# A change to a kernel

A Trainium2 kernel in raw Bass. Each change is traced through the code before it is run; then its result is given, and at the end why.

## The inputs

From the reference program:

~~~python
D_MODEL = 1024
BATCH = 1
SEQ = 512
DEPTH = 2
HEAD_DIM = 64
MLA_HEADS = 8
MLA_NOPE = 64
MLA_ROPE = 32
MLA_V = 64
MLA_Q_LORA = 384
MLA_KV_LORA = 256
ROPE_THETA = 10000.0
SWA_HEADS = 8
SWA_KV_HEADS = 2
SWA_WINDOW = 128
REL_BUCKETS = 32
REL_MAX_DIST = 128
FOX_HEADS = 16
D_FF = 4 * D_MODEL
D_PLE = 256
BLOCK_Q = 128
DN_ALPHA = (2 * DEPTH) ** 0.25
DN_BETA = (8 * DEPTH) ** -0.25
NORM_EPS = 1e-5
NEG_INF = -1e30
N_EVEN = (DEPTH + 1) // 2
N_ODD = DEPTH // 2
EVEN_SPLIT = (MLA_Q_LORA, MLA_KV_LORA, MLA_ROPE, SWA_HEADS * HEAD_DIM,
              SWA_KV_HEADS * HEAD_DIM, SWA_KV_HEADS * HEAD_DIM)
EVEN_IN = MLA_Q_LORA + MLA_KV_LORA + MLA_ROPE + (SWA_HEADS + 2 * SWA_KV_HEADS) * HEAD_DIM
EVEN_MIX = MLA_HEADS * MLA_V + SWA_HEADS * HEAD_DIM
ODD_SPLIT = (FOX_HEADS * HEAD_DIM, FOX_HEADS * HEAD_DIM, FOX_HEADS * HEAD_DIM, FOX_HEADS)
ODD_IN = 3 * FOX_HEADS * HEAD_DIM + FOX_HEADS
ODD_MIX = FOX_HEADS * HEAD_DIM
DEPTH_2 = 1
CHUNK = 64
HEAD_SIZE = 64
def setup_inputs(seed=0):
    out = dict(first_inputs(seed))
    for name, value in second_inputs(seed + 1).items():
        if name != "x":
            out[name + "_2"] = value
    return out
def setup_inputs(seed=0):
    import zlib
    import numpy as np
    out = dict(_drawn_inputs(seed))
    spreads = {}
    factors = {'rel_bias': 2.815,
     'ev_q_norm': 8.0,
     'ev_kv_norm': 8.0,
     'ev_sinks': 60.774,
     'ple_b_gate': 8.0,
     'b_gate_2': 3.838,
     'aaa_a0_2': 4.518,
     'k_k_2': 41.613,
     'k_a_2': 4.059,
     'ln_x_g_2': 4.556,
     'ln_x_b_2': 8.0,
     'conv_b_2': 5.172,
     'conv_ln_g_2': 3.585,
     'conv_ln_b_2': 8.0,
     'norm_ff_g_2': 3.524}
    for name, (base, spread) in spreads.items():
        noise = np.random.default_rng([zlib.crc32(name.encode()), seed]).standard_normal(out[name].shape)
        drawn = base * np.exp(spread * noise) if base else spread * noise
        out[name] = __import__('jax').numpy.asarray(drawn.astype(out[name].dtype))
    for name, factor in factors.items():
        out[name] = (out[name] * factor).astype(out[name].dtype)
    return out
~~~

## The kernel

This version passes the check below. Parts that the changes do not touch are left out, as marked.

~~~python
from contextlib import ExitStack
import numpy as np
import concourse.bass as bass
from concourse import mybir
F32 = mybir.dt.float32
F32R = mybir.dt.float32r
ALU = mybir.AluOpType
ACT = mybir.ActivationFunctionType
AX = mybir.AxisListType.X
P = 128
T = 512
D = 1024
NC = D // P
NB = T // P
SLOTS = 4
ALPHA = 4 ** 0.25
# ... lines 17 to 20 left out
class Idx:
    def __init__(self, turn, k):
        self.turn, self.k = turn, k
    def __add__(self, n):
        return Idx(self.turn, self.k + n)
    @property
    def v(self):
        return self.turn * 4 + self.k
    def over4(self):
        return self.turn + self.k // 4
    def over2(self):
        return self.turn * 2 + self.k // 2
class Walk:
    def __init__(self):
        self.p = 0
        self.g = 0
        self.mid = 0
        self.od = 0
        self.op = 0
        self.h = 0
        self.norm = 0
        self.nsq = 0
        self.u = 0
# ... lines 44 to 49 stand in the diff
        full -= 1
    if full >= 2:
        with eng.Fori(0, full) as t:
            for k in range(4):
                body(Idx(t, k))
    else:
        full = 0
    for j in range(4 * full, n):
        body(Idx(0, j))
# ... lines 59 to 61 left out
for _n, _c in (("q_norm", 3), ("kv_norm", 2), ("ln1_g", 16), ("ln1_b", 16), ("ln2_g", 16), ("ln2_b", 16),
# ... lines 63 to 70 left out
class Chain:
    def __init__(self, eng, sem):
        self.eng, self.sem, self.n, self.turn, self.per = eng, sem, 0, 0, 0
    def link(self, ins):
        self.n += 1
        ins.then_inc(self.sem, 1)
        self.eng.wait_ge(self.sem, self.turn * self.per + self.n)
# ... lines 78 to 95 left out
def build(nc, A, n_panels, b2_start):
    ctx = ExitStack()
    with ctx:
        def sb(name, shape, dt=F32, at=ctx):
            return at.enter_context(nc.sbuf_tensor("sb_" + name, shape, dt))
        def sem(name):
            return ctx.enter_context(nc.semaphore(name))
        raw = sb("raw", [P, SLOTS, D])
        wh = sb("wh", [P, SLOTS, D], F32R)
        wl = sb("wl", [P, SLOTS, D], F32R)
        x = sb("x", [P, NC, T])
        bh = [sb(f"bh{i}", [P, NC, T], F32R) for i in range(2)]
        bl = [sb(f"bl{i}", [P, NC, T], F32R) for i in range(2)]
        par = sb("par", [P, NPAR])
        ident = sb("ident", [P, P])
        ones = sb("ones", [P, P])
        mask = sb("mask", [P, P])
        t2 = sb("t2", [P, 2, T])
        sq = sb("sq", [P, 2, T])
        eps = sb("eps", [P, 4])
        w4 = sb("w4", [P, 4 * T])
        s1, s1c, sd, rs = (w4[:, i * T:(i + 1) * T] for i in range(4))
        psum = ctx.enter_context(nc.psum_tensor("banks", [P, 8, T], F32))
        def pcol(name, c=0):
            o = PAR[name][0]
            if isinstance(c, Idx):
                c = c.v
            return par[:, o + c:o + c + 1] if isinstance(c, int) else par[:, bass.ds(c + o, 1)]
# ... lines 124 to 126 left out
            pj = sb("pj", [P, NC, T], F32, part)
# ... lines 128 to 147 left out
                bias = sb("bias", [P, 8, 2 * P], F32, swa)
# ... lines 149 to 189 left out
        hi_ready, lo_ready = sem("hi_ready"), sem("lo_ready")
        panel_done, mid_done = sem("panel_done"), sem("mid_done")
        bank_free = [sem("bank0_free"), sem("bank1_free")]
        opnd_dve, opnd_pool = sem("opnd_dve"), sem("opnd_pool")
# ... lines 194 to 198 left out
        s1_ready, mu_done, d_ready, sq_ready, sq_used = (sem(n) for n in (
            "s1_ready", "mu_done", "d_ready", "sq_ready", "sq_used"))
        sd_ready, t_ready, nhi_ready = sem("sd_ready"), sem("t_ready"), sem("nhi_ready")
        pp_in, ph_ready, pl_ready, xn_ready, xnh_ready = (sem(n) for n in (
            "pp_in", "ph_ready", "pl_ready", "xn_ready", "xnh_ready"))
        s_ready, nm_ready, exp_done, rc_done, p_ready, pt_ready, pt_copied, o_ready, ohi_done = (sem(n) for n in (
            "s_ready", "nm_ready", "exp_done", "rc_done", "p_ready", "pt_ready", "pt_copied", "o_ready", "ohi_done"))
        qk_staged, v_staged, lat_sq, lat_ss, lat_sd, lat_t, lat_h, lat_l = (sem(n) for n in (
            "qk_staged", "v_staged", "lat_sq", "lat_ss", "lat_sd", "lat_t", "lat_h", "lat_l"))
        snk_ready, snk_done, brow_ps, brow_out, bias_in, fox_a, fox_b, const_set = (sem(n) for n in (
            "snk_ready", "snk_done", "brow_ps", "brow_out", "bias_in", "fox_a", "fox_b", "const_set"))
        brow_mm, fsel_in, qs_zero = sem("brow_mm"), sem("fsel_in"), sem("qs_zero")
        scaled, wk_in, wk_set, lora_h, lora_l, m_done, mrg_h, cw_in, yz, ysg = (sem(n) for n in (
            "scaled", "wk_in", "wk_set", "lora_h", "lora_l", "m_done", "mrg_h", "cw_in", "yz", "ysg"))
        lora_z, lora_t = sem("lora_z"), sem("lora_t")
        pair_pe, pair_act, pair_dve = sem("pair_pe"), sem("pair_act"), sem("pair_dve")
# ... lines 215 to 220 stand in the diff
        def span(kind, i):
            if kind == "swa":
                return (0, P, 0) if i == 0 else (P + 2 * P * (i - 1), 2 * P, i - 1)
            return P * (i * (i + 1) // 2), P * (i + 1), 0
        @block.sync
        def _(sp):
            for s in range(SLOTS):
                sp.dma_start(raw[:, s, :], A["w"][s]).then_inc(panel_in[s], 16)
                sp.dma_start(x[:, 2 * s:2 * s + 2, :], A["xT"][:, 2 * s:2 * s + 2, :]).then_inc(x_in[s], 16)
                if s == 0:
                    sp.dma_start(par[:, :], A["par"]).then_inc(par_in, 16)
                    sp.dma_start(ident[:, :], A["ident"]).then_inc(par_in, 16)
                    sp.dma_start(mask[:, :], A["mask"]).then_inc(par_in, 16)
            def load(q):
                s = q.k % SLOTS
                sp.wait_ge(lo_ready, (q + -3).v)
# ... lines 237 to 248 left out
        M_W, M_MM, M_P, M_TA, M_TW, M_X, M_Z, M_N = M_A, M_DG, M_R, M_B, M_K, M_BD, M_KD, M_AK
# ... lines 250 to 276 left out
        def bank(product):
# ... lines 278 to 312 left out
        def _(act):
            w = Walk()
            def split(q, forced=False):
                if isinstance(q.turn, int) and (q.v >= n_pan or (q.v == B2 + 2 and not forced)):
                    return
                s = q.k % SLOTS
                act.wait_ge(panel_in[s], q.over4() * 16 + 16)
                if q.k >= SLOTS:
                    act.wait_ge(panel_done, (q + -3).v)
                nc.scalar.copy(wh[:, s, :], raw[:, s, :]).then_inc(hi_ready, 1)
            def panels(n, body):
                p0, g0 = w.p, w.g
                def step(j):
                    split(j + (p0 + 3))
                    body(j, j + p0, (g0 + j.k) % 2)
                turns(act, n, step, w.p + n in (n_pan, B2))
                w.p += n
                w.g += n
            def up():
                u0 = w.u
                def body(j, p, b):
                    act.wait_ge(panel_done, (p + 1).v)
                    act.wait_ge(u_free, (j + (u0 + 1)).v)
                    nc.scalar.activation(sq[:, j.k % 2, :], psum[:, b, :], ACT.Relu).then_inc(bank_free[b], 1)
                panels(NC, body)
                w.u += NC
            def only_split(n):
                panels(n, lambda j, p, b: None)
            def squares(src, mean, chunks):
                for c in chunks:
                    n = w.nsq
                    if mean:
# ... lines 345 to 347 left out
                        act.wait_ge(sq_used, n - 1)
                    nc.scalar.activation(sq[:, c % 2, :], src[:, c, :], ACT.Square).then_inc(sq_ready, 1)
                    w.nsq += 1
            def root(mean):
# ... lines 352 to 357 stand in the diff
                squares(src, mean, range(NC))
                root(mean)
                if final:
# ... lines 361 to 393 stand in the diff
                    nc.scalar.activation(sq[:, 0, :], psum[:, b, :], ACT.Sigmoid,
                                         bias=pcol("ple_b", j + NC * layer)).then_inc(bank_free[b], 1)
                    act.wait_ge(xn_ready, (j + (x0 + 1)).v)
                    nc.scalar.copy(bh[1][:, j.v, :], x[:, j.v, :]).then_inc(xnh_ready, 1)
                panels(NC, body)
                w.ple += 1
            def attention(kind, units, chunk0):
                h0, g0 = w.h, w.g
                def exps(u, e, between=lambda: None):
                    n = u * 2 + (h0 + e)
                    for i in range(NB):
# ... lines 405 to 408 left out
                        nc.scalar.activation(pa[:, e, col:col + width], psum[:, 4 + i, 0:width], ACT.Exp,
                                             bias=nm[:, e, i:i + 1], accum_out=sm[:, e, i:i + 1]).then_inc(exp_done, 1)
# ... lines 411 to 422 left out
                def stage(u, e):
# ... lines 424 to 429 left out
                    last = nc.scalar.copy(qs[own, slot], qa[own, u, :])
                    if kind == "fox":
                        nc.scalar.copy(ks[own, slot], ka[own, u, :])
                        for a, dst in ((0, qs), (1, ks)):
                            k = u + (8 * a + (h0 - 16) // 2)
                            col = slice(k, k + 1) if isinstance(k, int) else bass.ds(k, 1)
                            last = nc.scalar.activation(dst[other, slot], fc[other, :], ACT.Identity,
                                                        scale=fsel[other, col], bias=fsel[other, 16 + a:17 + a])
                    last.then_inc(qk_staged, 1)
                def body(u):
# ... lines 440 to 533 left out
            act.dma_start(bias[:, :, :], bass.AP(scratch, P - 1, [[SWA_F - 1, P], [P * SWA_F, 8], [1, 2 * P]])).then_inc(bias_in, 16)
            for i in range(6):
                split(Idx(0, w.p + 3))
                b = w.g % 2
                if i == 0:
                    act.wait_ge(panel_done, w.p + 1)
                    nc.scalar.copy(ka[:, 0, :], psum[:, b, :]).then_inc(bank_free[b], 1)
                elif i == 1:
                    token_major(vs[:, :, :], b, w.p + 1)
                else:
                    act.wait_ge(panel_done, w.p + 1)
                    nc.scalar.activation(qa[:, i - 2, :], psum[:, b, :], ACT.Copy, scale=HEAD_SCALE).then_inc(bank_free[b], 1)
# ... lines 546 to 560 stand in the diff
            b = w.g % 2
            act.wait_ge(fsel_in, 32)
            act.wait_ge(panel_done, w.p + 1)
            nc.scalar.activation(ft[:, 0, :], psum[:, b, :], ACT.Identity, bias=fsel[:, 18:19]).then_inc(bank_free[b], 1)
# ... lines 565 to 569 left out
            nc.scalar.activation(ft[:, 2, :], ft[:, 1, :], ACT.Exp, scale=-1.0).then_inc(act_step, 1)
            act.wait_ge(act_step, 2)
            nc.scalar.activation(ft[:, 1, :], ft[:, 2, :], ACT.Ln, bias=1.0).then_inc(fox_a, 1)
            for grp in range(GROUPS):
                p0, g0 = w.p, w.g
                def queries(j, p, b):
                    act.wait_ge(panel_done, (p + 1).v)
                    nc.scalar.activation(qa[:, j.v, :], psum[:, b, :], ACT.Copy, scale=HEAD_SCALE).then_inc(bank_free[b], 1)
                act.wait_ge(qk_staged, 16 + 8 * grp)
                panels(4, queries)
                only_split(4)
                act.wait_ge(v_staged, 8 + 8 * grp)
                for i in range(2):
                    split(Idx(0, w.p + 3))
                    split(Idx(0, w.p + 4))
                    act.wait_ge(panel_done, w.p + 2)
                    for t in range(2):
                        b = w.g % 2
                        nc.scalar.copy(va[:, 2 * t:2 * t + 2, 2 * P * i:2 * P * (i + 1)],
                                       psum[:, b, :].rearrange("p (a n) -> p a n", a=2)).then_inc(bank_free[b], 1)
# ... lines 590 to 596 stand in the diff
            act.dma_start(wm[:, :, :], A["wm"]).then_inc(wk_in, 16)
            act.dma_start(o64[:, :], A["o64"]).then_inc(wk_in, 16)
            norm(x, False, ((xn_ready, 16),))
            act.wait_ge(scaled, 1)
            split(Idx(0, B2 + 2), forced=True)
            act.wait_ge(scaled, 2)
            for i, dst in enumerate((la, rn, zr, zv)):
                split(Idx(0, w.p + 3))
                b = w.g % 2
                act.wait_ge(panel_done, w.p + 1)
                if i >= 2:
                    act.wait_ge(wk_set, 1)
                nc.scalar.copy(dst, psum[:, b, :]).then_inc(bank_free[b], 1)
# ... lines 610 to 621 left out
            def pair(c):
                p0, g0, m0 = w.p, w.g, w.mid
# ... lines 624 to 697 left out
            g0 = w.g
            def sigmoid(j, p, b):
                if j.k % 2 == 0:
                    act.wait_ge(panel_done, (p + 1).v)
                    act.wait_ge(bank_free[1 - b], (j + (g0 - 3)).over2() + 1)
                    nc.scalar.activation(sq[:, j.k // 2, :], psum[:, b, :], ACT.Sigmoid,
                                         bias=pcol("b_gate", j.over4()) if j.k else 0.0).then_inc(bank_free[b], 1)
# ... lines 705 to 725 left out
            for part_name in MLP:
                if part_name[0] == "U":
                    up()
                else:
                    only_split(NC)
            norm(x, False, ((bank_free[w.g % 2], w.g // 2), (bank_free[1 - w.g % 2], (w.g + 1) // 2)), final=True)
        @block.vector
        def _(dve):
            w = Walk()
            chain = Chain(dve, dve_step)
            link = chain.link
            def panels(n, body, links=0):
                p0, g0 = w.p, w.g
                chain.turns(n, lambda j: body(j, j + p0, (g0 + j.k) % 2, j + g0), links)
                w.p += n
                w.g += n
# ... lines 742 to 758 stand in the diff
                    dve.wait_ge(bank_free[b], g.over2() + 1)
                    h = sq[:, j.k % 2, :]
                    nc.vector.tensor_tensor(bh[hb][:, j.v, :], h, h, ALU.mult)
                    nc.vector.tensor_tensor(t2[:, j.k % 2, :], h, h, ALU.mult).then_inc(u_free, 1)
                    dve.wait_ge(u_free, (j + (u0 + 3)).v)
                    nc.vector.tensor_tensor(bl[hb][:, j.v, :], t2[:, j.k % 2, :], bh[hb][:, j.v, :].bitcast(F32),
                                            ALU.subtract).then_inc(opnd_dve, 1)
# ... lines 766 to 771 stand in the diff
                for c in range(NC):
                    nc.vector.tensor_tensor(src[:, c, :], src[:, c, :], psum[:, 2, :], ALU.subtract).then_inc(d_ready, 1)
                dve.wait_ge(sd_ready, w.norm + 1)
                link(nc.vector.reciprocal(rs, sd))
                for c in range(NC):
                    nc.vector.scalar_tensor_tensor(src[:, c, :], src[:, c, :], pcol(*gcol(c)), rs,
                                                   ALU.mult, ALU.mult).then_inc(t_ready, 1)
                w.norm += 1
                w.mean += 1
                w.op += NC
            def rms_norm(gain, final=False):
                dve.wait_ge(sd_ready, w.norm + 1)
                link(nc.vector.reciprocal(rs, sd))
                for c in range(NC):
                    dst = x[:, c, :] if final else t2[:, c % 2, :]
                    if c >= 2 and not final:
                        dve.wait_ge(opnd_pool, w.op + c - 1)
# ... lines 789 to 797 stand in the diff
                def body(j, p, b, g):
                    dve.wait_ge(bank_free[b], g.over2() + 1)
                    link(nc.vector.tensor_tensor(t2[:, 0, :], sq[:, 0, :], pj[:, j.v, :], ALU.mult))
                    nc.vector.tensor_tensor(x[:, j.v, :], x[:, j.v, :], t2[:, 0, :], ALU.add).then_inc(xn_ready, 1)
                    dve.wait_ge(xnh_ready, (j + (x0 + 1)).v)
                    nc.vector.tensor_tensor(bl[1][:, j.v, :], x[:, j.v, :], bh[1][:, j.v, :].bitcast(F32),
                                            ALU.subtract).then_inc(opnd_dve, 1)
                panels(NC, body, links=1)
                w.ple += 1
                w.od += NC
            def attention(kind, units, chunk0):
                h0, g0 = w.h, w.g
# ... lines 810 to 880 left out
            def rotate(dst, b, scale):
# ... lines 882 to 884 left out
                for d in dst:
                    last = nc.vector.tensor_tensor(d, rt[64:96, 0, :], rt[64:96, 1, :], ALU.add)
# ... lines 887 to 933 left out
            link(nc.vector.reciprocal(s1, s1c))
            for c in range(5):
                col = pcol("kv_norm", c) if c < 2 else pcol("q_norm", c - 2)
                nc.vector.scalar_tensor_tensor(lat[:, c, :], lat[:, c, :], col, rs if c < 2 else s1,
                                               ALU.mult, ALU.mult).then_inc(lat_t, 1)
            for c in range(5):
                dve.wait_ge(lat_h, c + 1)
                nc.vector.tensor_tensor(latl[:, c, :], lat[:, c, :], lath[:, c, :].bitcast(F32), ALU.subtract).then_inc(lat_l, 1)
# ... lines 942 to 944 left out
            dve.wait_ge(brow_mm, 1)
            dve.wait_ge(bias_in, 64)
            nc.vector.tensor_scalar(nsink[:, :], sink[:, :], -1.0, None, ALU.mult)
# ... lines 948 to 963 stand in the diff
            dve.wait_ge(fsel_in, 32)
            link(nc.vector.memset(fone, 1.0))
            dve.wait_ge(fox_a, 1)
            link(nc.vector.scalar_tensor_tensor(ft[:, 2, :], ft[:, 0, :], 0.0, ft[:, 1, :], ALU.min, ALU.subtract))
            nc.vector.tensor_tensor_scan(fc[:, :], fone, ft[:, 2, :], 0.0, ALU.mult, ALU.add).then_inc(fox_b, 1)
            for grp in range(GROUPS):
                skip(4)
                dve.wait_ge(qk_staged, 16 + 8 * grp)
                def keys(j, p, b, g):
                    dve.wait_ge(panel_done, (p + 1).v)
                    nc.vector.tensor_copy(ka[:, j.v, :], psum[:, b, :]).then_inc(bank_free[b], 1)
# ... lines 975 to 981 stand in the diff
            for q, gains in ((B2 + 2, (0, 1)), (B2 + 3, (2, 2))):
                s = q % SLOTS
                dve.wait_ge(panel_in[s], q // SLOTS * 16 + 16)
                for k in range(NC):
                    if gains[0] == gains[1]:
                        c = slice(k * P, k * P + P)
                        last = nc.vector.tensor_scalar(raw[:, s, c], raw[:, s, c], pcol("mu_lora", gains[0] * NC + k),
                                                       None, ALU.mult)
                        continue
                    for e in range(2):
                        c = slice(k * P + 64 * e, k * P + 64 * e + 64)
                        last = nc.vector.tensor_scalar(raw[:, s, c], raw[:, s, c], pcol("mu_lora", gains[e] * NC + k),
                                                       None, ALU.mult)
                last.then_inc(scaled, 1)
# ... lines 996 to 1020 left out
            V = nc.vector
            def pair(c):
                g0 = w.g
# ... lines 1024 to 1057 left out
                st.did(pair_dve, "ready", V.scalar_tensor_tensor(sq[:, 1, :], psum[:, 7, :], 64.0, zv, ALU.mult, ALU.mult))
# ... lines 1059 to 1135 left out
            p0, g0 = w.p, w.g
            def branches(c):
# ... lines 1138 to 1143 left out
                def taps(some):
                    for tap in some:
                        dst = t2[:, 0, :] if tap % 2 else y[:, c, :]
                        if tap == 1:
                            ins = V.tensor_scalar(dst, ub[:, tap:tap + T], cw[:, c, tap:tap + 1], None, ALU.mult)
                        else:
                            ins = V.scalar_tensor_tensor(dst, ub[:, tap:tap + T], cw[:, c, tap:tap + 1], dst, ALU.mult, ALU.add)
# ... lines 1151 to 1170 left out
            norm(lambda c: ("cln_g", c), y)
            for c in range(NC):
                dve.wait_ge(ysg, c + 1)
                V.tensor_tensor(y[:, c, :], y[:, c, :], sq[:, c % 2, :], ALU.mult).then_inc(yz, 1)
            def merged(j, p, b, g):
                slot = j.k % 2
                dve.wait_ge(panel_done, (p + 1).v)
                V.tensor_tensor(t2[:, slot, :], psum[:, b, :], sg[:, j.v, :], ALU.mult).then_inc(bank_free[b], 1)
                dve.wait_ge(bank_free[b], g.over2() + 1)
                V.tensor_tensor(mg[:, j.v, :], mg[:, j.v, :], t2[:, slot, :], ALU.add).then_inc(m_done, 1)
                dve.wait_ge(mrg_h, (j + 1).v)
# ... lines 1182 to 1194 stand in the diff
            w = Walk()
            def low(q, forced=False):
                if isinstance(q.turn, int) and (q.v >= n_pan or (q.v == B2 + 2 and not forced)):
                    return
                s = q.k % SLOTS
                pool.wait_ge(hi_ready, (q + 1).v)
                nc.gpsimd.tensor_tensor(wl[:, s, :], raw[:, s, :], wh[:, s, :].bitcast(F32), ALU.subtract).then_inc(lo_ready, 1)
            def panels(n):
                p0 = w.p
                turns(pool, n, lambda j: low(j + (p0 + 3)), w.p + n in (n_pan, B2))
                w.p += n
            def norm(bo, src=x, between=lambda c: None):
                for c in range(NC):
                    between(c)
                    pool.wait_ge(nhi_ready, NC * w.norm + c + 1)
                    y_c = t2[:, c % 2, :] if src is t2 else src[:, c, :]
                    nc.gpsimd.tensor_tensor(bl[bo][:, c, :], y_c, bh[bo][:, c, :].bitcast(F32),
                                            ALU.subtract).then_inc(opnd_pool, 1)
                w.norm += 1
                w.op += NC
            def attention(kind, units):
                h0, q0, v0 = w.h, w.qs, w.vs
# ... lines 1217 to 1234 left out
                def scale(u, e):
# ... lines 1236 to 1241 left out
                def body(u):
# ... lines 1243 to 1280 left out
            panels(6)
            w.g += 6
            attention("swa", 4)
            panels(NC)
# ... lines 1285 to 1294 stand in the diff
            pool.dma_start(fsel[:, 0:18], A["fsel"]).then_inc(fsel_in, 16)
            pool.dma_start(fsel[:, 18:19], A["bf"]).then_inc(fsel_in, 16)
            panels(1)
            w.g += 1
# ... lines 1299 to 1306 left out
            norm(0, t2)
            low(Idx(0, B2 + 2), forced=True)
# ... lines 1309 to 1332 left out
            p0 = w.p
# ... lines 1334 to 1342 left out
            norm(1, y, between)
            panels(NC)
            panels(NC)
            norm(0, t2)
            panels(8 * NC)
        @block.tensor
        def _(pe):
            w = Walk()
            def three(out, hi_a, lo_a, hi_b, lo_b, first, last):
                nc.tensor.matmul(out, hi_a, hi_b, start=first, stop=False)
                nc.tensor.matmul(out, hi_a, lo_b, start=False, stop=False)
                return nc.tensor.matmul(out, lo_a, hi_b, start=False, stop=last)
# ... lines 1355 to 1360 stand in the diff
                    p, b = j + p0, (g0 + j.k) % 2
                    s = p.k % SLOTS
                    pe.wait_ge(lo_ready, (p + 1).v)
                    bank_wait(b, j + g0)
                    for k in range(NC):
                        if ready:
                            pe.wait_ge(ready[0], ready[1] + k + 1)
                        c = slice(k * P, k * P + P)
                        last = three(psum[:, b, :], wh[:, s, c], wl[:, s, c], bh[bo][:, k, :], bl[bo][:, k, :],
                                     k == 0, k == NC - 1)
                    last.then_inc(panel_done, 1)
                turns(pe, n, step)
                w.p += n
                w.g += n
            def token_major(bo):
# ... lines 1376 to 1379 left out
                for tb in range(NB):
                    r = slice(tb * P, tb * P + P)
                    for k in range(NC):
                        c = slice(k * P, k * P + P)
                        last = three(psum[:, b, r], bh[bo][:, k, r], bl[bo][:, k, r], wh[:, s, c], wl[:, s, c],
# ... lines 1385 to 1388 left out
            def token_major_wide(bo):
                for half_k in range(2):
                    s = w.p % SLOTS
                    pe.wait_ge(lo_ready, w.p + 1)
                    for tb in range(NB):
# ... lines 1394 to 1399 left out
                        for i in range(4):
                            k = 4 * half_k + i
                            c = slice(i * 2 * P, i * 2 * P + 2 * P)
                            last = three(psum[:, b, cols], bh[bo][:, k, r], bl[bo][:, k, r], wh[:, s, c], wl[:, s, c],
# ... lines 1404 to 1407 left out
            def short(tiles, hi, lo, n_k):
                s = w.p % SLOTS
                pe.wait_ge(lo_ready, w.p + 1)
                for t in range(tiles):
                    b = w.g % 2
                    bank_wait(b, Idx(0, w.g))
                    for k in range(n_k):
                        c = slice((t * n_k + k) * P, (t * n_k + k + 1) * P)
                        last = three(psum[:, b, :], wh[:, s, c], wl[:, s, c], hi[:, k, :], lo[:, k, :], k == 0, k == n_k - 1)
                    last.then_inc(mid_done if t < tiles - 1 else panel_done, 1)
                    w.g += 1
                w.mid += tiles - 1
                w.p += 1
            def norm_mean():
# ... lines 1422 to 1427 stand in the diff
                for c in range(NC):
                    pe.wait_ge(sq_ready, w.nsq + c + 1)
                    nc.tensor.matmul(psum[:, 3, :], ones[:, :], sq[:, c % 2, :], start=(c == 0), stop=(c == NC - 1)).then_inc(sq_used, 1)
                w.nsq += NC
                w.norm += 1
            def attention(kind, units):
                h0, g0, q0, v0 = w.h, w.g, w.qs, w.vs
                def scores(u, e, i):
# ... lines 1436 to 1446 left out
                    if kind == "swa":
# ... lines 1448 to 1450 left out
                        last = nc.tensor.matmul(out, ident[:, :], bias[:, k, lo_c:2 * P].rearrange("p a b -> p (a b)"),
                                                start=False, stop=True)
                    else:
                        last = nc.tensor.matmul(out[:, width - P:width], ident[:, :], mask[:, :], start=False, stop=True)
                    last.then_inc(s_ready, 1)
                def turn(u, e, i):
# ... lines 1457 to 1461 left out
                    for c in range(0, width, P):
                        last = nc.tensor.transpose(psum[:, 2 + i % 2, c:c + P], pa[:, e, col + c:col + c + P], ident[:, :])
                    last.then_inc(pt_ready, 1)
                def values(u, e, i):
# ... lines 1466 to 1474 left out
                    for c in range(0, width, P):
                        last = nc.tensor.matmul(psum[r, b, i * P:i * P + P], vs[:, kb + c // P, r], w4[:, col + c:col + c + P],
# ... lines 1477 to 1489 left out
                def body(u):
# ... lines 1491 to 1516 left out
            for grp in range(GROUPS):
# ... lines 1518 to 1520 left out
                for t in range(2):
                    b = w.g % 2
                    bank_wait(b, Idx(0, w.g))
                    for a in range(2):
                        r = slice((2 * t + a) * P, (2 * t + a + 1) * P)
                        for k in range(2):
                            c = slice(k * 2 * P, (k + 1) * 2 * P)
                            last = three(psum[:, b, a * 2 * P:(a + 1) * 2 * P], lath[:, k, r], latl[:, k, r], wh[:, s, c], wl[:, s, c],
                                         k == 0, k == 1)
                    last.then_inc(panel_done if t else mid_done, 1)
                    w.g += 1
                w.mid += 1
# ... lines 1533 to 1536 left out
            pe.wait_ge(bias_in, 64)
            nc.tensor.matmul(psum[0:8, 3, 0:SWA_F], relb[:, :], oneh[:, :], start=True, stop=True).then_inc(brow_mm, 1)
            panels(1, 1)
            token_major(1)
# ... lines 1541 to 1562 stand in the diff
                panels(NC, 0, ready=(opnd_pool, w.op))
                w.op += NC
                w.od += NC
            feed_forward_and_gate(0)
            panels(1, 1, ready=(opnd_dve, w.od - NC))
            for grp in range(GROUPS):
                panels(8, 1)
# ... lines 1570 to 1576 stand in the diff
            panels(4, 0, ready=(opnd_pool, w.op))
            w.op += NC
            pe.wait_ge(wk_in, 32)
            pe.wait_ge(lora_l, 2)
            def pair(c):
                p0, g0 = w.p, w.g
                def tile_bank(i):
                    b = (g0 + i) % 2
                    pe.wait_ge(bank_free[b], c * 3 + (g0 + i) // 2)
                    return b
                def dense_part(b, s, ks):
                    for k in ks:
                        cols = slice(k * P, k * P + P)
                        last = three(psum[:, b, :], wh[:, s, cols], wl[:, s, cols], bh[0][:, k, :], bl[0][:, k, :],
# ... lines 1591 to 1620 left out
            def mean(c):
                st.wait(half_act, c, "o")
                st.wait(half_dve, c, "s8")
                st.did(post_pe, "mean", nc.tensor.matmul(psum[:, 2, :], o64[:, :], zr, start=True, stop=True))
# ... lines 1625 to 1806 left out
    A = {"w": stream}
# ... lines 1808 to 1811 left out
    src = {"q_norm": "ev_q_norm", "kv_norm": "ev_kv_norm", "ln1_g": "ln1_g", "ln1_b": "ln1_b", "ln2_g": "ln2_g",
           "ln2_b": "ln2_b", "ple_b": "ple_b_gate", "norm_mix": "norm_mix_g_2", "b_gate": "b_gate_2",
           "mu_rkv": "mu_rkv_2", "mu_lora": "mu_lora_2", "w0": "decay_w0_2", "a0": "aaa_a0_2", "k_k": "k_k_2",
           "k_a": "k_a_2", "r_k": "r_k_2", "lnx_g": "ln_x_g_2", "lnx_b": "ln_x_b_2", "conv_b": "conv_b_2",
           "cln_g": "conv_ln_g_2", "cln_b": "conv_ln_b_2", "norm_ff": "norm_ff_g_2", "norm_fin": "norm_final_g_2"}
# ... lines 1817 to 1851 left out
    A = {n: nc.dram_tensor(n, a.shape, mybir.dt.from_np(a.dtype), kind="ExternalInput").ap() for n, a in arrays.items()}
# ... lines 1853 to 1856 left out
~~~

## The check

Each version is built for the chip and then run in the instruction-level simulator with its race detector on. The run must end, and the outputs must be finite and agree with the reference within bounds. A version can fail by a data race, a semaphore race, a deadlock, NaN or inf, wrong values, a read of memory that it has not written, or a refusal by the build. The simulator fills memory that was never written with NaN and refuses most reads of bytes that still belong to an earlier tile.

## Change 1, to the kernel above

~~~diff
--- before.py
+++ after.py
@@ -44,6 +44,7 @@
         self.ple = 0
         self.nd = 0
         self.mean = 0
+        self.ln = 0
 def turns(eng, n, body, peel_last=False):
     full = n // 4
     if peel_last and n % 4 == 0:
@@ -215,6 +216,8 @@
         post_pe, post_act, post_dve = sem("post_pe"), sem("post_act"), sem("post_dve")
         half_pe, half_act, half_dve, half_pool = sem("half_pe"), sem("half_act"), sem("half_dve"), sem("half_pool")
         stored = sem("stored")
+        ln_part, ln_shift, ln_d, ln_sq, ln_sq_used, ln_sums, ln_mu, ln_ss, ln_dsq, ln_var, ln_sub = (sem(n) for n in (
+            "ln_part", "ln_shift", "ln_d", "ln_sq", "ln_sq_used", "ln_sums", "ln_mu", "ln_ss", "ln_dsq", "ln_var", "ln_sub"))
         block = ctx.enter_context(nc.Block())
         n_pan = n_panels
         MLP = ("U0", "U1", "D0", "U2", "D1", "U3", "D2", "D3")
@@ -352,6 +355,44 @@
                 act.wait_ge(sq_used, w.nsq)
                 nc.scalar.activation(sd, psum[:, 3, :], ACT.Sqrt, bias=eps_col[mean]).then_inc(sd_ready, 1)
                 w.norm += 1
+            def stream_squares():
+                n0 = NC * w.ln
+                def square(c):
+                    act.wait_ge(ln_d, n0 + c + 1)
+                    if c >= 2:
+                        act.wait_ge(ln_sq_used, (NC - 1) * w.ln + c - 1)
+                    nc.scalar.activation(sq[:, c % 2, :], x[:, c, :], ACT.Square).then_inc(ln_sq, 1)
+                for j in range(NC):
+                    split(Idx(0, w.p + 3))
+                    for c in {3: (0, 1, 2), 4: (3,), 5: (4,), 6: (5,), 7: (6,)}.get(j, ()):
+                        square(c)
+                    w.p += 1
+                    w.g += 1
+                return square
+            def stream_norm(square, bcol, ple_layer=None):
+                if ple_layer is not None:
+                    split(Idx(0, w.p + 3))
+                square(NC - 1)
+                act.wait_ge(ln_mu, w.ln + 1)
+                nc.scalar.activation(sd, psum[:, 2, :], ACT.Square).then_inc(ln_dsq, 1)
+                act.wait_ge(ln_var, w.ln + 1)
+                nc.scalar.activation(sd, s1, ACT.Sqrt, bias=eps[:, 0:1]).then_inc(sd_ready, 1)
+                w.ln += 1
+                w.norm += 1
+                if ple_layer is not None:
+                    for i in range(4):
+                        projected(0, i)
+                for c in range(NC):
+                    act.wait_ge(t_ready, NC * (w.norm - 1) + c + 1)
+                    nc.scalar.activation(bh[0][:, c, :], x[:, c, :], ACT.Identity, bias=pcol(*bcol(c)))
+                    nc.scalar.activation(x[:, c, :], x[:, c, :], ACT.Identity, bias=pcol(*bcol(c))).then_inc(nhi_ready, 1)
+                    if ple_layer is not None and c < 4:
+                        projected(1, c)
+                if ple_layer is not None:
+                    split(Idx(0, w.p + 4))
+                    w.mid += 6
+                    w.p += 2
+                    w.g += 8
             def norm(src, mean, after=(), bcol=None, bo=0, final=False):
                 for sema, n in after:
                     act.wait_ge(sema, n)
@@ -361,33 +402,24 @@
                     return
                 for c in range(NC):
                     act.wait_ge(t_ready, NC * (w.norm - 1) + c + 1)
-                    if mean:
-                        nc.scalar.activation(bh[bo][:, c, :], src[:, c, :], ACT.Identity, bias=pcol(*bcol(c)))
-                        nc.scalar.activation(src[:, c, :], src[:, c, :], ACT.Identity, bias=pcol(*bcol(c))).then_inc(nhi_ready, 1)
-                    else:
-                        nc.scalar.copy(bh[bo][:, c, :], t2[:, c % 2, :]).then_inc(nhi_ready, 1)
+                    nc.scalar.copy(bh[bo][:, c, :], t2[:, c % 2, :]).then_inc(nhi_ready, 1)
             def silu(c):
                 act.wait_ge(t_ready, NC * (w.norm - 1) + c + 1)
                 nc.scalar.activation(sq[:, c % 2, :], y[:, c, :], ACT.Sigmoid, bias=pcol("cln_b", c))
                 nc.scalar.activation(y[:, c, :], y[:, c, :], ACT.Identity, bias=pcol("cln_b", c)).then_inc(ysg, 1)
                 act.wait_ge(yz, c + 1)
                 nc.scalar.copy(bh[1][:, c, :], y[:, c, :]).then_inc(nhi_ready, 1)
-            def ple(layer):
+            def ple_high(layer):
                 act.wait_ge(pp_in, 16 * (layer + 1))
                 nc.scalar.copy(ph[:, :, :], praw).then_inc(ph_ready, 1)
-                p0, g0 = w.p, w.g
-                for q in range(2):
-                    split(Idx(0, p0 + q + 3))
-                    for i in range(4):
-                        if i < 3:
-                            act.wait_ge(mid_done, w.mid + 3 * q + i + 1)
-                        else:
-                            act.wait_ge(panel_done, p0 + q + 1)
-                        b = (g0 + i) % 2
-                        nc.scalar.copy(pj[:, 4 * q + i, :], psum[:, b, :]).then_inc(bank_free[b], 1)
-                w.mid += 6
-                w.p += 2
-                w.g += 8
+            def projected(q, i):
+                if i < 3:
+                    act.wait_ge(mid_done, w.mid + 3 * q + i + 1)
+                else:
+                    act.wait_ge(panel_done, w.p + q + 1)
+                b = (w.g + i) % 2
+                nc.scalar.copy(pj[:, 4 * q + i, :], psum[:, b, :]).then_inc(bank_free[b], 1)
+            def ple(layer):
                 x0 = NC * w.ple
                 def body(j, p, b):
                     act.wait_ge(panel_done, (p + 1).v)
@@ -546,15 +578,17 @@
                 w.p += 1
                 w.g += 1
             attention("swa", 4, 4)
-            only_split(NC)
             def feed_forward_and_gate(layer):
-                norm(x, True, (), lambda c: ("ln1_b", NC * layer + c))
+                stream_norm(stream_squares(), lambda c: ("ln1_b", NC * layer + c))
                 for part_name in MLP:
-                    if part_name[0] == "U":
+                    if part_name == "D3":
+                        ple_high(layer)
+                        last_square = stream_squares()
+                    elif part_name[0] == "U":
                         up()
                     else:
                         only_split(NC)
-                norm(x, True, (), lambda c: ("ln2_b", NC * layer + c))
+                stream_norm(last_square, lambda c: ("ln2_b", NC * layer + c), ple_layer=layer)
                 ple(layer)
             feed_forward_and_gate(0)
             split(Idx(0, w.p + 3))
@@ -590,7 +624,6 @@
                         w.g += 1
                     w.p += 2
                 attention("fox", 4, 4 * grp)
-            only_split(NC)
             feed_forward_and_gate(1)
             st = Steps(act, pair_act, post_act, half_act)
             act.wait_ge(xn_ready, 16)
@@ -742,17 +775,53 @@
             def skip(n):
                 w.p += n
                 w.g += n
-            def residual(scale, total):
-                if total:
-                    link(nc.vector.memset(s1, 0.0))
+            def residual(scale):
                 def body(j, p, b, g):
                     dve.wait_ge(panel_done, (p + 1).v)
                     nc.vector.scalar_tensor_tensor(x[:, j.v, :], x[:, j.v, :], scale, psum[:, b, :],
                                                    ALU.mult, ALU.add).then_inc(bank_free[b], 1)
-                    if total:
-                        dve.wait_ge(bank_free[b], g.over2() + 1)
-                        link(nc.vector.tensor_tensor(s1, s1, x[:, j.v, :], ALU.add))
-                panels(NC, body, links=int(total))
+                panels(NC, body)
+            def residual_streamed(scale):
+                n0, q0 = NC * w.ln, (NC - 1) * w.ln
+                def less_shift(c):
+                    nc.vector.scalar_tensor_tensor(x[:, c, :], psum[:, 4, :], -4.0, x[:, c, :],
+                                                   ALU.mult, ALU.add).then_inc(ln_d, 1)
+                def sum_d(a, c):
+                    dve.wait_ge(ln_d, n0 + c + 1)
+                    ins = nc.vector.tensor_tensor(s1, a, x[:, c, :], ALU.add)
+                    if c == NC - 2:
+                        ins.then_inc(ln_sums, 1)
+                    else:
+                        link(ins)
+                def sum_squares(c):
+                    dve.wait_ge(ln_sq, n0 + c + 1)
+                    a = sq[:, 0, :] if c == 1 else s1c
+                    nc.vector.tensor_tensor(s1c, a, sq[:, c % 2, :], ALU.add).then_inc(ln_sq_used, 2 if c == 1 else 1)
+                    dve.wait_ge(ln_sq_used, q0 + c + 1)
+                for j in range(NC):
+                    g = w.g + j
+                    b = g % 2
+                    dve.wait_ge(panel_done, w.p + j + 1)
+                    nc.vector.scalar_tensor_tensor(x[:, j, :], x[:, j, :], scale, psum[:, b, :],
+                                                   ALU.mult, ALU.add).then_inc(bank_free[b], 1)
+                    dve.wait_ge(bank_free[b], g // 2 + 1)
+                    if j == 1:
+                        nc.vector.tensor_tensor(s1, x[:, 0, :], x[:, 1, :], ALU.add).then_inc(ln_part, 1)
+                    elif j == 2:
+                        dve.wait_ge(ln_shift, w.ln + 1)
+                        for c in range(3):
+                            less_shift(c)
+                        dve.wait_ge(ln_d, n0 + 1)
+                        sum_d(x[:, 0, :], 1)
+                        sum_d(s1, 2)
+                    elif j >= 3:
+                        less_shift(j)
+                        if j < NC - 1:
+                            sum_d(s1, j)
+                        for c in {3: (1, 2), 4: (3,), 5: (4,), 6: (5, 6)}.get(j, ()):
+                            sum_squares(c)
+                w.p += NC
+                w.g += NC
             def up(hb):
                 u0, d0 = w.u, w.od
                 def body(j, p, b, g):
@@ -766,6 +835,26 @@
                 panels(NC, body)
                 w.u += NC
                 w.od += NC
+            def norm_streamed(gcol):
+                m0 = NC * w.ln
+                def less_mean(c):
+                    nc.vector.tensor_tensor(x[:, c, :], x[:, c, :], psum[:, 2, :], ALU.subtract).then_inc(ln_sub, 1)
+                dve.wait_ge(ln_dsq, w.ln + 1)
+                dve.wait_ge(ln_ss, w.ln + 1)
+                nc.vector.tensor_tensor(s1, psum[:, 3, :], sd, ALU.subtract).then_inc(ln_var, 1)
+                less_mean(0)
+                less_mean(1)
+                dve.wait_ge(sd_ready, w.norm + 1)
+                link(nc.vector.reciprocal(rs, sd))
+                for c in range(NC):
+                    dve.wait_ge(ln_sub, m0 + c + 1)
+                    nc.vector.scalar_tensor_tensor(x[:, c, :], x[:, c, :], pcol(*gcol(c)), rs,
+                                                   ALU.mult, ALU.mult).then_inc(t_ready, 1)
+                    if c + 2 < NC:
+                        less_mean(c + 2)
+                w.norm += 1
+                w.ln += 1
+                w.op += NC
             def norm(gcol, src=x):
                 nc.vector.tensor_copy(s1c, s1).then_inc(s1_ready, 1)
                 dve.wait_ge(mu_done, w.mean + 1)
@@ -789,9 +878,10 @@
                     nc.vector.scalar_tensor_tensor(dst, x[:, c, :], pcol(gain, c), rs, ALU.mult, ALU.mult).then_inc(t_ready, 1)
                 w.norm += 1
                 w.op += NC
-            def ple(layer):
+            def ple_low(layer):
                 dve.wait_ge(ph_ready, layer + 1)
                 nc.vector.tensor_tensor(pl[:, :, :], praw, ph[:, :, :].bitcast(F32), ALU.subtract).then_inc(pl_ready, 1)
+            def ple(layer):
                 w.p += 2
                 w.g += 8
                 x0 = NC * w.ple
@@ -948,16 +1038,20 @@
             nc.vector.tensor_tensor(brow[:, :], psum[0:8, 3, 0:SWA_F], negm[:, :], ALU.add).then_inc(brow_ps, 1)
             skip(6)
             attention("swa", 4, 4)
-            residual(ALPHA, True)
+            residual_streamed(ALPHA)
             def feed_forward_and_gate(layer):
-                norm(lambda c: ("ln1_g", NC * layer + c))
+                norm_streamed(lambda c: ("ln1_g", NC * layer + c))
                 for part_name in MLP:
                     q = int(part_name[1])
                     if part_name[0] == "U":
                         up(1 + q % 2)
                     else:
-                        residual(ALPHA if q == 0 else 1.0, q == 3)
-                norm(lambda c: ("ln2_g", NC * layer + c))
+                        if q == 3:
+                            ple_low(layer)
+                            residual_streamed(1.0)
+                        else:
+                            residual(ALPHA if q == 0 else 1.0)
+                norm_streamed(lambda c: ("ln2_g", NC * layer + c))
                 ple(layer)
             feed_forward_and_gate(0)
             skip(1)
@@ -975,7 +1069,7 @@
                 panels(4, keys)
                 skip(4)
                 attention("fox", 4, 4 * grp)
-            residual(ALPHA, True)
+            residual_streamed(ALPHA)
             feed_forward_and_gate(1)
             st = Steps(dve, pair_dve, post_dve, half_dve)
             wait_tile = lambda b, count: dve.wait_ge(bank_free[b], count)
@@ -1182,13 +1276,13 @@
                 V.tensor_tensor(ml[:, j.v, :], mg[:, j.v, :], mh[:, j.v, :].bitcast(F32), ALU.subtract).then_inc(opnd_dve, 1)
             panels(NC, merged)
             w.od += NC
-            residual(1.0, False)
+            residual(1.0)
             rms_norm("norm_ff")
             for part_name in MLP:
                 if part_name[0] == "U":
                     up(1 + int(part_name[1]) % 2)
                 else:
-                    residual(1.0, False)
+                    residual(1.0)
             rms_norm("norm_fin", final=True)
         @block.gpsimd
         def _(pool):
@@ -1285,10 +1379,11 @@
             w.g += NC
             def feed_forward_and_gate(layer):
                 norm(0)
+                pool.dma_start(praw, A["pT"][:, 2 * layer:2 * layer + 2, :]).then_inc(pp_in, 16)
                 panels(8 * NC)
+                panels(1)
                 norm(0)
-                pool.dma_start(praw, A["pT"][:, 2 * layer:2 * layer + 2, :]).then_inc(pp_in, 16)
-                panels(2)
+                panels(1)
                 panels(NC)
                 w.g += 8 * NC + 8 + NC
             feed_forward_and_gate(0)
@@ -1355,6 +1450,21 @@
             def bank_wait(b, g):
                 if not isinstance(g.turn, int) or g.v >= 2:
                     pe.wait_ge(bank_free[b], g.over2())
+            def arriving(bo, ready):
+                for j in range(2):
+                    pe.wait_ge(lo_ready, w.p + j + 1)
+                    bank_wait((w.g + j) % 2, Idx(0, w.g + j))
+                for k in range(NC):
+                    pe.wait_ge(ready[0], ready[1] + k + 1)
+                    c = slice(k * P, k * P + P)
+                    for j in range(2):
+                        s, b = (w.p + j) % SLOTS, (w.g + j) % 2
+                        last = three(psum[:, b, :], wh[:, s, c], wl[:, s, c], bh[bo][:, k, :], bl[bo][:, k, :],
+                                     k == 0, k == NC - 1)
+                        if k == NC - 1:
+                            last.then_inc(panel_done, 1)
+                w.p += 2
+                w.g += 2
             def panels(n, bo, ready=None):
                 p0, g0 = w.p, w.g
                 def step(j):
@@ -1422,6 +1532,22 @@
                 pe.wait_ge(s1_ready, w.mean + 1)
                 w.mean += 1
                 nc.tensor.matmul(psum[:, 2, :], ones[:, :], s1c, start=True, stop=True).then_inc(mu_done, 1)
+            def panels_and_sums(bo):
+                def total(bank, term, start, stop):
+                    return nc.tensor.matmul(psum[:, bank, :], ones[:, :], term, start=start, stop=stop)
+                panels(3, bo)
+                pe.wait_ge(ln_part, w.ln + 1)
+                total(4, s1, True, True).then_inc(ln_shift, 1)
+                panels(NC - 3, bo)
+                pe.wait_ge(ln_sums, w.ln + 1)
+                total(2, s1, True, False)
+                pe.wait_ge(ln_sq_used, (NC - 1) * (w.ln + 1))
+                total(3, s1c, True, False)
+                pe.wait_ge(ln_d, NC * (w.ln + 1))
+                total(2, x[:, NC - 1, :], False, True).then_inc(ln_mu, 1)
+                pe.wait_ge(ln_sq, NC * (w.ln + 1))
+                total(3, sq[:, (NC - 1) % 2, :], False, True).then_inc(ln_ss, 1)
+                w.ln += 1
             def norm(mean):
                 if mean:
                     norm_mean()
@@ -1541,22 +1667,24 @@
             panels(4, 1)
             pe.wait_ge(bias_in, 80)
             attention("swa", 4)
-            panels(NC, 0)
             def feed_forward_and_gate(layer):
-                norm(True)
+                panels_and_sums(0)
                 for part_name in MLP:
                     q = int(part_name[1])
                     if part_name[0] == "U":
-                        panels(NC, 0, ready=(opnd_pool, w.op) if q == 0 else None)
                         if q == 0:
+                            arriving(0, (opnd_pool, w.op))
                             w.op += NC
+                        panels(NC - 2 * (q == 0), 0)
                         w.ud = w.od = w.od + NC
                         if q == 0:
                             w.d0 = w.od - NC
                     else:
                         pe.wait_ge(opnd_dve, w.d0 + NC * (q + 1))
-                        panels(NC, 1 + q % 2)
-                norm(True)
+                        if q == 3:
+                            panels_and_sums(1 + q % 2)
+                        else:
+                            panels(NC, 1 + q % 2)
                 pe.wait_ge(pl_ready, layer + 1)
                 short(4, ph, pl, 2)
                 short(4, ph, pl, 2)
@@ -1570,7 +1698,6 @@
                 token_major_wide(1)
                 token_major_wide(1)
                 attention("fox", 4)
-            panels(NC, 0)
             feed_forward_and_gate(1)
             st = Steps(pe, pair_pe, post_pe, half_pe)
             norm(False)
~~~

### Trace

1. Hunks in order.
 - Walk gains `ln`; eleven `ln_*` semaphores are added.
 - ACT: `stream_squares` and `stream_norm` (sq, sd, s1, banks 2 and 0/1, pj, x, bh[0]). The mean branch leaves `norm`. `ple` splits into `ple_high`, `projected` and `ple`.
 - DVE: `residual` loses its total. `residual_streamed` (x, s1, s1c, banks 0/1/4), `norm_streamed` (banks 2/3, s1, sd, rs) and `ple_low` are added.
 - Pool: the praw DMA moves ahead of `panels(8 * NC)`; `panels(2)` becomes 1, norm, 1.
 - PE: `arriving` interleaves two panels in two banks; `panels_and_sums` uses banks 4, 2 and 3.

2. Is the shifted variance right? `ones` serves as a 1/D matrix, since the old norm subtracted psum 2 directly. `total(4, s1)` holds (sum of x0+x1 over 256 values)/1024, so `-4.0` times it subtracts their mean. Bank 2 gets the sum of d0..d6 from s1, then d7. Bank 3 gets squares 0..6 from s1c, then square 7. `psum[:, 3, :]` minus the squared bank 2 is the variance of d, and subtracting bank 2 from d centres x. The algebra holds. `eps_col` is not printed, so `eps[:, 0:1]` cannot be matched to it.

3. DVE, first pass, g even. j=0 updates x0 and waits on its own bank_free count. j=1 does the same, then s1=x0+x1 and ln_part=1. PE runs three panels, waits ln_part 1, writes bank 4, ln_shift=1. DVE j=2 waits ln_shift before touching x0..x2, giving ln_d 1,2,3. The first rewrite of s1, `sum_d(x[:, 0, :], 1)`, comes after PE read s1. Each later sum waits ln_d c+1, and s1 is linked. c=6 raises ln_sums instead, and no DVE instruction reads s1 until norm.

4. Does the square ring overrun? sums: c=1 adds 2, c=2..6 add 1, so 7 in all, matching `(NC - 1) * w.ln`. Square 2 needs 1 (sum 1 gives 2, sq[0] consumed). Square 4 needs 3 (sum 2 done). Square 7 needs 6 (sum 5 done, sq[1] free). DVE waits q0+c+1 after each: 2,3,...,7. The counts agree.

5. Can ACT and DVE wait on each other? ACT j=3 splits p0+6 (panel_done p0+3), then squares 0,1,2. Square 2 needs DVE's sum 1 at j=3, which needs panel 3, split at j=0. DVE j=6 wants squares 5 and 6. Square 5 is at ACT j=6. Square 6 is at ACT j=7 after a split waiting panel_done p0+7, meaning panels 0..6. Panel 6 is already done when DVE is at j=6. Square 6 needs ln_d 7 (issued before these sums) and sq_used 5 (sum 4, j=5). No cycle there.

6. The end of the sums: PE waits ln_sums, ln_sq_used 7, ln_d 8, ln_sq 8. Square 7 is issued by ACT before its ln_mu wait, and PE needs it only for ln_ss. ACT reads bank 2 after ln_mu. DVE waits `ln_dsq` and `ln_ss`, so its bank 2 reads begin after ACT's read ended. Could a bank collision arise? PE then writes only banks 0 and 1; banks 2 and 3 have no concurrent second engine.

7. `sd`: ACT squares into it, DVE reads it (ln_var), ACT overwrites with the root after ln_var, DVE waits sd_ready before the reciprocal. s1 is overwritten by DVE only after PE's ln_mu, through ln_dsq. less_mean(7) overwrites x7 after both PE (ln_mu) and ACT (ln_sq to ln_ss) read it. Each gain step waits m0+c+1 on ln_sub, which covers the same-engine read-after-write that the Trainium skill's VectorE page says the DRAIN does not.

8. The w4 slices held transposed probabilities for attention. DVE's first s1 write follows panel_done of the residual, and PE matmuls complete in program order per the skill's TensorE page, so attention's reads are over. Bank 4: DVE's last read raises ln_d 8, which PE awaits, so later fox scores are ordered.

9. The ple split order. Let E be the end of D3. ACT has split to E+2; then E+3 (needs panel_done E), norm, E+4 (needs E+1). Pool does `panels(8 * NC)` to E+2, `panels(1)` E+3, norm, E+4. The orders match. PE's shorts need lo_ready E+1 and E+2, already met. `projected(0,i)` waits mid+1..3 then panel_done E+1; `projected(1,c)` waits mid+4..6 then E+2. Banks alternate from w.g, and the offset of four keeps parity. mid, p and g advance by 6, 2 and 8, as on PE.

10. Could ACT's bank_free increments meet a DVE wait? ACT reaches `projected` only after ln_mu, hence ln_d 8, issued past DVE's j=7 bank_free wait. No mix-up. `ple` still waits `g.over2() + 1` at the advanced g.

11. `arriving`: both banks are waited for, with lo_ready p+1 and p+2. Accumulation groups sit in different banks, so one start flag leaves the other's written-bits alone. Each closes at k=7 with panel_done in order. The remaining six panels unroll, since full=1 becomes 0; 3 and 5 likewise. w.op still grows by 8.

12. Old counters. s1_ready/mu_done lose both producer and `w.mean` on DVE and PE alike; sq_ready/sq_used lose `w.nsq` on both sides. The d_ready wait in `squares` is in left-out lines; Walk's `nd` suggests its own count, which streaming leaves alone. sd_ready and t_ready follow w.norm, raised on both ACT and DVE.

13. The praw DMA now flies during the MLP. praw's definition is left out. It is used as an unsliced view, so it shares some buffer. Were it t2, `up` would clash; were it in pj, pj is idle until `projected`, which follows pl_ready through PE. The printed lines do not settle it. Pool issues the DMA after all eight nhi_ready of LN1, so earlier attention and previous-layer users are over. ple_high waits pp_in, ple_low waits ph_ready, PE waits pl_ready. For layer 1, ph's readers ended long before.

14. ACT's first squares for the second model start at n=0 without a sq_used wait. `act.wait_ge(xn_ready, 16)` covers DVE's last sq reads, and panel_done covers PE's.

15. Weighing: every count closes, and no fault follows from printed lines. The riskiest access is the early praw load, ordered by nhi_ready on its start side and pp_in on its reads, with its aliasing unseen. Next is DVE's overwrite of x and s1, closed by `dve.wait_ge(ln_dsq, w.ln + 1)` and `ln_ss`. The forecast is a pass, with a race on praw as the remaining doubt.

Verdict before the run: it passes the check (chance of passing: 79 in 100).

### Result

The version passed the check. It also gave the right result on a Trainium2 chip.

## Why change 1 passed

A near version failed with a data race:

~~~text
PsumBankConflict: PSUM bank conflict (core 0): Activation READ(banks) and the earlier DVE READ(banks) both use PSUM bank 2, partitions 0-31, and nothing orders them: the earlier instruction is DVE instruction #351 and engine Activation is only synchronized with DVE instructions through #350.
Prior Instruction I-3976 : DVE TensorTensor wait:S[ln_mu]>=1 out=[dt.float32@sb_x_set:[[4096, 128], [1, 512]]] in=[dt.float32@sb_x_set:[[4096, 128], [1, 512]], dt.float32@banks_set+1024:[[4096, 128], [1, 512]]] op=AluOpType.subtract  update:S[ln_sub]++1
[cut]
~~~

From that version to this one:

~~~diff
--- before.py
+++ after.py
@@ -840,11 +840,9 @@
                 def less_mean(c):
                     nc.vector.tensor_tensor(x[:, c, :], x[:, c, :], psum[:, 2, :], ALU.subtract).then_inc(ln_sub, 1)
-                dve.wait_ge(ln_mu, w.ln + 1)
-                less_mean(0)
                 dve.wait_ge(ln_dsq, w.ln + 1)
                 dve.wait_ge(ln_ss, w.ln + 1)
                 nc.vector.tensor_tensor(s1, psum[:, 3, :], sd, ALU.subtract).then_inc(ln_var, 1)
+                less_mean(0)
                 less_mean(1)
-                less_mean(2)
                 dve.wait_ge(sd_ready, w.norm + 1)
                 link(nc.vector.reciprocal(rs, sd))
@@ -853,6 +851,6 @@
                     nc.vector.scalar_tensor_tensor(x[:, c, :], x[:, c, :], pcol(*gcol(c)), rs,
                                                    ALU.mult, ALU.mult).then_inc(t_ready, 1)
-                    if c + 3 < NC:
-                        less_mean(c + 3)
+                    if c + 2 < NC:
+                        less_mean(c + 2)
                 w.norm += 1
                 w.ln += 1
~~~

The easiest place to break is PSUM bank 2 after PE closes the mean there. Two engines want it: ACT's `nc.scalar.activation(sd, psum[:, 2, :], ACT.Square).then_inc(ln_dsq, 1)` and DVE's `less_mean`, which subtracts `psum[:, 2, :]`. The passing version puts `dve.wait_ge(ln_dsq, w.ln + 1)` before every `less_mean`, so ACT's read has completed before DVE reads the bank.

The near version issued `less_mean(0)` after only `dve.wait_ge(ln_mu, w.ln + 1)`. ACT's square waits on that same `ln_mu`, so both reads became ready together. The message names exactly this pair: the Activation READ and the DVE TensorTensor with `wait:S[ln_mu]>=1` and `update:S[ln_sub]++1`, on bank 2, nothing ordering them.

The rule is in the message and in the Trainium skill's PSUM page: two engines on one bank and quadrant collide, reads against reads included. The same wait also protects `ln_var`'s rewrite of `s1` and DVE's read of `sd`. On the other side, PE's close of bank 3 is covered by `dve.wait_ge(ln_ss, w.ln + 1)`.

The trace in hindsight. The forecast was right. Step 6 decided it: it closed bank 2 with DVE's `ln_dsq` and `ln_ss` waits, the point where the near version failed. Step 7 used the same waits for `sd`, `s1` and `x`.

Step 14 holds for the earliest squares only: `w.nsq` is 0 there, and the later ones of that norm meet the printed `act.wait_ge(sq_used, n - 1)`, whose condition is on a left-out line. Step 3 is inexact where it says that DVE waits `ln_shift` "before touching x0..x2": at j=2 the residual update of x2 comes before that wait, and the subtractions of the shift come after it. This changes nothing, because PE's bank 4 matmul reads s1 and not x2.

Step 2 left `eps_col` open and step 13 left praw's buffer open, both on left-out lines. The pass shows no fault in either within the simulator, and the chip result was right. Step 12 rested on a guess about `nd`.

To carry over. When a new ScalarE read of a PSUM bank joins VectorE reads of the same bank, check that one engine waits on the other's completion; a shared wait on the PE producer does not order two reads, and they conflict too.
